# A change to a kernel

A Trainium2 kernel in Tile for eight cores. Each change is traced through the code before it is run; then its result is given, and at the end why.

## The inputs

From the reference program:

~~~python
D_MODEL = 1024
BATCH = 1
SEQ = 512
DEPTH = 1
N_META = 16
GLA_H = 4
GLA_DK = D_MODEL // 2 // GLA_H
GLA_DV = D_MODEL // GLA_H
GLA_LR = 16
GLA_TAU = 16.0
GLA_CHUNK = 64
DSA_H = 16
DSA_DH = D_MODEL // DSA_H
DSA_Q_LORA = D_MODEL // 4
DSA_KV_LAT = D_MODEL // 8
IDX_H = 8
IDX_D = 64
TOPK_MAX = 256
QBLK = 128
ML_H = 4
ML_DK = D_MODEL // 2 // ML_H
ML_DV = D_MODEL // ML_H
ML_CONV = 4
ML_CHUNK = 64
T5_BUCKETS = 32
T5_MAX_DIST = 128
D_FF = 4 * D_MODEL
EPS = 1e-6
NEG = -1e30
COL_SPLITS = (
    GLA_H * GLA_DK, GLA_H * GLA_DK, GLA_H * GLA_DV, GLA_H * GLA_DV, GLA_LR,
    DSA_Q_LORA, DSA_KV_LAT, IDX_D, IDX_H,
    ML_H * ML_DK, ML_H * ML_DK, ML_H * ML_DV, ML_H * ML_DV, ML_H, ML_H,
    D_MODEL, D_MODEL, D_MODEL,
)
N_COLS = sum(COL_SPLITS)
kernel_name = "hybrid_gla_dsa_mlstm_trunk"
~~~

The reference program's inputs, by name, type and shape, before any split over the cores:

~~~text
x: bfloat16 [1, 512, 1024]
meta_tokens: bfloat16 [16, 1024]
t5_bias: bfloat16 [32, 16]
g_pre_mix: bfloat16 [1, 1024]
w_in: bfloat16 [1, 1024, 9696]
b_in: bfloat16 [1, 9696]
w_gla_a2: bfloat16 [1, 16, 512]
b_gla_a: bfloat16 [1, 512]
g_gla_head: bfloat16 [1, 256]
w_br_gla: bfloat16 [1, 1024, 1024]
g_dsa_q: bfloat16 [1, 256]
w_dsa_uq: bfloat16 [1, 256, 2048]
w_idx_q: bfloat16 [1, 256, 512]
g_dsa_kv: bfloat16 [1, 128]
w_dsa_uv: bfloat16 [1, 16, 128, 64]
idx_ln_g: bfloat16 [1, 64]
idx_ln_b: bfloat16 [1, 64]
w_br_dsa: bfloat16 [1, 1024, 1024]
ml_conv: bfloat16 [1, 4, 1024]
ml_f_bias: bfloat16 [1, 4]
g_ml_head: bfloat16 [1, 256]
w_br_ml: bfloat16 [1, 1024, 1024]
w_out: bfloat16 [1, 1024, 1024]
g_post_mix: bfloat16 [1, 1024]
g_pre_mlp: bfloat16 [1, 1024]
w_up: bfloat16 [1, 1024, 4096]
w_down: bfloat16 [1, 4096, 1024]
g_post_mlp: bfloat16 [1, 1024]
~~~

## The kernel

This version passes the check below. Parts that the changes do not touch are left out, as marked.

~~~python
import math
import ml_dtypes
import numpy as np
import concourse.bass as bass
from concourse import mybir
BF = mybir.dt.bfloat16
F32 = mybir.dt.float32
AF = mybir.ActivationFunctionType
ALU = mybir.AluOpType
AX = mybir.AxisListType
GROUPS = [list(range(8))]
NEG = -1e30
EPS = 1e-6
O_GQ, O_GK, O_GV, O_GR, O_GA = 0, 512, 1024, 2048, 3072
# ... lines 15 to 20 stand in the diff
def input_shard_spec():
    return {
        "w_gla_a2": (None, None, ("core_a", "core_b")),
        "b_gla_a": (None, ("core_a", "core_b")),
        "g_gla_head": (None, "hbm"),
        "g_ml_head": (None, "hbm"),
        "ml_f_bias": (None, ("core_a", "core_b")),
# ... lines 28 to 30 left out
def _bucket(n):
    n = np.maximum(n, 0)
    nf = np.maximum(n, 1).astype(np.float32)
    v = np.log(nf / np.float32(16)) / np.float32(math.log(8.0)) * np.float32(16)
    large = np.minimum(16 + v.astype(np.int32), 31)
    return np.where(n < 16, n, large)
def _consts():
    bf, fp = {}, {}
    eye = np.eye(128, dtype=np.float32)
    bf["ident"] = eye
    rev = np.zeros((128, 128), np.float32)
# ... lines 42 to 50 left out
    bf["sel"] = sel.reshape(128, 256)
    idx = np.arange(128)
    s, t = idx[:, None], idx[None, :]
    tl = [(s <= t), (s > t)]
    for h in LEVELS:
# ... lines 56 to 58 left out
        tl.append(np.where(right, (s > mid) & (s <= t), (s > t) & (s <= mid)))
    bf["tl"] = np.concatenate([a.astype(np.float32) / 16 for a in tl], axis=1)
    p32, c32 = (idx % 32)[:, None], np.arange(32)[None, :]
# ... lines 62 to 66 left out
    bf["mc"] = np.concatenate([a.astype(np.float32) for a in mc], axis=1)
    bf["big"] = (s > t) * np.float32(1e30)
    oh = np.zeros((33, NJ), np.float32)
    n = 527 - np.arange(NJ)
    b = _bucket(n)
    for j in range(NJ):
        oh[b[j] if n[j] >= 0 else 32, j] = 1
    tlm = np.zeros((128, 16), np.float32)
# ... lines 75 to 80 stand in the diff
    dup[:64, :64] = np.eye(64)
    dup[:64, 64:] = np.eye(64)
    fp["dup"] = dup
    fp["dupi"] = np.ascontiguousarray(dup[:64].T)
    swap = np.zeros((128, 128), np.float32)
    swap[:64, 64:] = np.eye(64)
    swap[64:, :64] = np.eye(64)
    fp["swap"] = swap
    fp["pair"] = swap + eye
    fp["onesf"] = np.ones((128, 128), np.float32)
    fp["tri"] = (s <= t).astype(np.float32)
    tq = 16 + np.arange(512).reshape(8, 64, 1)
    sk = np.arange(528).reshape(1, 1, 528)
    causal = np.where(sk <= tq, -1e-30 * sk, NEG).astype(np.float32)
    return bf, fp, causal, oh
def _pack(d):
    off, cols = {}, []
    o = 0
    for k, v in d.items():
        off[k] = (o, v.shape[1])
        o += v.shape[1]
        cols.append(np.asarray(v, np.float32))
    return off, np.concatenate(cols, axis=1)
# ... lines 104 to 112 left out
    def rearrange(self, *a, **k):
        return Later(lambda: self.get().rearrange(*a, **k))
# ... lines 115 to 137 left out
def kernel(tc, ins, outs):
    nc = tc.nc
    rec = Recorder()
    V, S, G = rec.engine("DVE", nc.vector), rec.engine("ACT", nc.scalar), rec.engine("POOL", nc.gpsimd)
    PE, SY = rec.engine("PE", nc.tensor), rec.engine("SP", nc.sync)
# ... lines 143 to 150 left out
    win = ins["w_in"][0].rearrange("(k p) c -> p k c", p=128)
    b_in = ins["b_in"]
    with tc.sbuf_pool(name="sb", bufs=1) as p, tc.sbuf_pool(name="rot", bufs=2) as rp, \
# ... lines 154 to 156 left out
        def sb(shape, dt=BF, name=None):
            n = (math.prod(shape[1:]) * (4 if dt == F32 else 2) + 31) // 32 * 32
            segs = pools[0 if n <= 544 else 1]
            best = None
            for i in range(len(segs)):
                size, when, j = 0, 0, i
                while j < len(segs) and segs[j][2] is not None and size < n:
                    size += segs[j][1]
                    when = max(when, segs[j][2])
                    j += 1
                if size >= n and (best is None or when < best[0]):
                    best = (when, i, j)
            if best is None:
                print({k: v[1] for k, v in live.items()})
            assert best is not None, (name, n, [x[:2] for x in segs if x[2] is not None])
            _, i, j = best
            start, rest = segs[i][0], sum(x[1] for x in segs[i:j]) - n
            new = [[start, n, None]]
            if rest:
                new.append([start + n, rest, segs[j - 1][2]])
            segs[i:j] = new
            live[name] = (start, n)
            if PLACES is not None:
                PLACES.append((name, start, n))
            return p.tile(list(shape), dt, name=name, offset=start)
        live = {}
        def free(names):
            clock[0] += 1
            for nm in names.split():
                start = live.pop(nm)[0]
                for x in pools[0] + pools[1]:
                    if x[0] == start:
                        x[2] = clock[0]
        def rpt(shape, dt, name):
            return Later(lambda: rp.tile(shape, dt, name=name))
        def exchange_(dst, dv, src, how):
            with tc.collective(replica_groups=GROUPS, shared_outs=[dst], sems=1) as cc:
                (a,) = cc.sems
                i1 = cc.remote_dma_broadcast_einops(dv, src, remote_sem=a, **how)
# ... lines 196 to 198 left out
        def ps1(name="b1"):
            return Later(lambda: pp.tile([128, 512], F32, name=name, tag="b1", bufs=3))
        def pd2(name):
            return Later(lambda: pp.tile([128, 2, 512], F32, name=name, tag="d2", bufs=2))
        def pdt(name):
            return Later(lambda: pp.tile([128, 512], F32, name=name, tag="dt", bufs=1))
        pid = nc.sync.partition_id()
        hd = pid // 2
        S.preload_act_table_set("natural_log_exp_and_others")
        epst = sb([128, 1], F32, "epst")
        V.memset(epst[:], EPS)
        lnc = sb([128, 1], F32, "lnc")
        V.memset(lnc[:], math.log(0.25 * 128 ** -0.5))
        xo = sb([80, 1024], BF, "xo")
        SY.dma_start(out=xo[0:64, :], in_=ins["x"][0, bass.ds(pid * 64, 64), :])
        cb = sb([128, NB], BF, "cb")
        SY.dma_start(out=cb[:, 0:128], in_=d_b[:, 0:128])
        SY.dma_start(out=xo[64:80, :], in_=ins["meta_tokens"][:, :])
        def CB(k):
            return cb[:, boff[k][0]:boff[k][0] + boff[k][1]]
        rowt = [sb([8, 128], BF, "rowsa"), sb([8, 128], BF, "rowsb"), sb([64, 128], BF, "rowsc")]
# ... lines 220 to 222 left out
        def row(names, ap, w=128, g=2):
            k0 = rc[g]
            for nm, k in names:
                rn[nm] = (g, rc[g])
                rc[g] += k
            (SY if g == 2 else S).dma_start(out=rowt[g][k0:rc[g], 0:w], in_=ap)
# ... lines 229 to 236 stand in the diff
        row([("gdq", 2)], ins["g_dsa_q"][0].rearrange("(k p) -> k p", p=128), g=1)
        wdsa = sb([128, 8, 456], BF, "wdsa")
        for kk in range(0, 8, 4):
            SY.dma_start(out=wdsa[:, kk:kk + 4, :], in_=win[:, kk:kk + 4, O_DSA:O_DSA + 456])
        cf = sb([128, NF], F32, "cf")
        SY.dma_start(out=cf[:], in_=d_f[:, :])
        def CF(k):
# ... lines 244 to 249 stand in the diff
        SY.dma_start(out=cb[:, 128:NB], in_=d_b[:, 128:NB])
        t5 = sb([33, 16], BF, "t5")
        V.memset(t5[32:33, :], NEG)
        SY.dma_start(out=t5[0:32, :], in_=ins["t5_bias"][:, :])
        oh = sb([33, 592], BF, "oh")
# ... lines 255 to 262 stand in the diff
        ba2 = sb([1, 128], BF, "ba2")
        SY.dma_start(out=ba2[:], in_=ins["b_gla_a"][0:1, :])
        def wload(name, off, n=128):
            t = sb([128, 8, n], BF, name)
            SY.dma_start(out=t[:], in_=win[:, :, bass.ds(off, n)])
            return t
        wuq = sb([128, 2, 2048], BF, "wuq")
        wuv = sb([128, 16, 64], BF, "wuv")
        wv = sb([128, 8, 258], BF, "wv")
        SY.dma_start(out=wv[:, :, 0:128], in_=win[:, :, bass.ds(pid * 128 + O_GV, 128)])
# ... lines 273 to 283 stand in the diff
        row([("bgate", 3)], b_in[0, bass.ds(pid * 384 + O_GATE, 384)].rearrange("(k p) -> k p", p=128))
        row([("ggh", 1)], ins["g_gla_head"][0:1, :])
        row([("gmh", 1)], ins["g_ml_head"][0:1, :])
        row([("g2", 8)], ins["g_post_mix"][0].rearrange("(k p) -> k p", p=128))
        row([("g3", 8)], ins["g_pre_mlp"][0].rearrange("(k p) -> k p", p=128))
        wgk = wload("wgk", hd * 128 + O_GK)
        wgq = wload("wgq", hd * 128 + O_GQ)
        wmk = wload("wmk", hd * 128 + O_MK)
        wmq = wload("wmq", hd * 128 + O_MQ)
        ident, identf, ones, onesf = CB("ident"), CF("identf"), CB("ones"), CF("onesf")
        def mm(out, lhsT, rhs, start=True, stop=True, **kw):
            return PE.matmul(out, lhsT, rhs, start=start, stop=stop, **kw)
# ... lines 296 to 310 stand in the diff
            g, i = rn[name]
            return colt[g][0:np_, i + k:i + k + n]
        columns(0)
        g1 = col("g1", 0, 128, 8)
        junk = rpt([128, 1024], BF, name="junk")
        ss = sb([128, 8], F32, "ss")
# ... lines 317 to 324 stand in the diff
        pxo = pd2("pxo")
        for hf in range(2):
# ... lines 327 to 333 stand in the diff
            V.tensor_tensor(xlo[:, ks, :], val[:, ks, :], xhi[:, ks, :], op=ALU.subtract)
        for i in range(4):
            jn = rpt([128, 1024], BF, name="junk")
            S.activation(jn[:], xt[:, i, :], AF.Square, accum_out=ss[:, i:i + 1])
        rstd_(rs[:, 0:4], ss[:, 0:4], 1.0 / 1024)
        pz = pd2("pz")[:, 0, :]
# ... lines 340 to 349 stand in the diff
        S.activation(jk[0:64, :], zd[0:64, 0:256], AF.Square, scale=1.0 / 16, accum_out=st[0:64, 0:1])
        S.activation(jk[:, 0:128], zd[:, 256:384], AF.Square, scale=128 ** -0.5, accum_out=st[:, 1:2])
        bs = sb([80, 6], F32, "bs")
        ba = sb([80, 2], F32, "bagg")
        V.bn_stats(bs[:], zd[:, 384:448])
        V.bn_aggr(ba[:], bs[:])
        V.tensor_copy(st[:, 2:3], ba[:, 1:2])
        sr = sb([80, 4], F32, "sr")
        own_act = rstd_(sr[:, 0:3], st[:, 0:3], 1.0, 80)
        cqn = sb([64, 256], F32, "cqn")
        kvn = sb([80, 128], BF, "kvn")
        kin = sb([80, 2, 64], F32, "kin")
        V.tensor_scalar(kin[:], zd[:, 384:448].unsqueeze(1).to_broadcast([80, 2, 64]), ba[:, 0:1], sr[:, 2:3], op0=ALU.subtract, op1=ALU.mult)
        V.tensor_scalar(cqn[:], zd[0:64, 0:256], sr[0:64, 0:1], None, op0=ALU.mult)
        V.tensor_scalar(kvn[:], zd[:, 256:384], sr[:, 1:2], None, op0=ALU.mult)
        columns(1)
        ptk = pdt("ptk")
        mm(ptk[:, 0:80], kin[:].rearrange("p a d -> p (a d)"), identf[0:80, 0:80])
        own_pe = mm(ptk[:, 80:160], kvn[:], ident[0:80, 0:80])
        kf = sb([128, 80], F32, "kf")
        kp = sb([128, 80], BF, "kp")
        kvT = sb([128, 528], BF, "kvT")
        kiT = sb([128, 528], BF, "kiT")
        kko = sb([128, 2, 64], BF, "kko")
        V.tensor_scalar(kf[:], ptk[:, 0:80], col("lng"), col("lnb"), op0=ALU.mult, op1=ALU.add)
        V.tensor_scalar(kko[:, 1, :], ptk[:, 80:144], col("gkv"), None, op0=ALU.mult)
        V.tensor_copy(kp[:], kf[:])
        V.tensor_tensor(kp[64:128, :], kf[64:128, :], kp[64:128, :], op=ALU.subtract)
        own_dve = V.tensor_copy(kko[:, 0, :], kp[:, 0:64])
        kkr = sb([128, 8, 2, 64], BF, "kkr")
        exchange(kkr[:], kkr[:].rearrange("p r a t -> p r (a t)"), kko[:].rearrange("p a t -> p (a t)"), repeat="R p f -> S p R f")
        V.tensor_copy(kiT[:, 0:16], kp[:, 64:80])
        V.tensor_scalar(kvT[:, 0:16], ptk[:, 144:160], col("gkv"), None, op0=ALU.mult)
        ptq = pdt("ptq")
        for k in range(2):
            mm(ptq[:, k * 64:k * 64 + 64], cqn[:, k * 128:(k + 1) * 128], identf[0:64, 0:64])
        mm(ptq[:, 128:136], CF("dup")[0:64, :], zd[0:64, 448:456])
        cqT = sb([128, 2, 64], F32, "cqT")
        cqTb = sb([128, 2, 64], BF, "cqTb")
        cqTl = sb([128, 2, 64], BF, "cqTl")
        for k in range(2):
            S.activation(cqT[:, k, :], ptq[:, k * 64:k * 64 + 64], AF.Copy, scale=col("gdq", k))
        S.copy(cqTb[:], cqT[:])
        V.tensor_tensor(cqTl[:], cqT[:], cqTb[:], op=ALU.subtract)
        wsel = sb([128, 4], F32, "wsel")
        for h2 in range(2):
            V.tensor_copy(wsel[h2 * 64:h2 * 64 + 64, :],
                          ptq[h2 * 64:h2 * 64 + 64, 128:136].rearrange("p (j h) -> p j h", h=2)[:, :, h2])
        w2 = sb([128, 4, 64], F32, "w2")
        for j in range(4):
# ... lines 400 to 411 stand in the diff
            cs = slice(q * 256, q * 256 + 256)
            S.copy(qih[:, cs], pqi[:, cs])
# ... lines 414 to 420 stand in the diff
            pt = ps1("pxn")
            for i in range(4):
                mm(pt[:, i * 128:(i + 1) * 128], xt[:, i, k * 128:(k + 1) * 128], dg[:, i, :])
            if k % 2 == 0:
                V.tensor_scalar(xn[:, k, 16:528], pt[:], g1[:, k:k + 1], None, op0=ALU.mult)
            else:
                S.activation(xn[:, k, 16:528], pt[:], AF.Copy, scale=g1[:, k:k + 1])
# ... lines 428 to 433 left out
        SY.dma_start(out=dscr[:], in_=vb[:])
        bias = sb([128, 8, 528], BF, "bias")
        for h2 in range(2):
            base = dscr[h2:h2 + 1, :]
            SY.dma_start(out=bias[h2 * 64:h2 * 64 + 64, :, :],
                         in_=bass.AP(tensor=base.tensor, offset=base.offset, ap=[[1, 64], [2 * 592, 8], [1, 528]]))
        def hold(t):
            G.tensor_copy(t, kkr[0:1, 0, 0, 0:1])
        for ap in (wuq[0:1, 0, 0:1], wuv[0:1, 0, 0:1]):
            hold(ap)
        SY.dma_start(out=wuq[:], in_=ins["w_dsa_uq"][0].rearrange("(k p) c -> p k c", p=128))
        SY.dma_start(out=wuv[:], in_=ins["w_dsa_uv"][0].rearrange("h c d -> c h d"))
# ... lines 446 to 503 left out
        oT = sb([128, 16, 64], BF, "oT")
        selm = CB("sel").rearrange("p (x c) -> p x c", x=2)
        for j in range(8):
            pt = pd2("plg")
            for x in range(2):
                xs = slice(x * 264, (x + 1) * 264)
                mm(pt[:, x, 0:264], CB("rev"), bias[:, j, xs], start=True, stop=False)
# ... lines 511 to 516 left out
            S.activation(P[:].rearrange("p (x t) -> p x t", x=2), pt[:, :, 0:264], AF.Exp, bias=nm[:], accum_out=sm[:])
            V.reciprocal(sm[:], sm[:])
            dgr = rpt([128, 128], BF, name="dgr")
            V.tensor_scalar(dgr[:], ident, sm[:], None, op0=ALU.mult)
            ptt = pdt("ptt")
# ... lines 522 to 526 left out
            V.tensor_copy(PTs[:, 0:4, :].rearrange("p q t -> p (q t)"), ptt[:, 0:512])
            S.copy(PTs[0:16, 4, :], pt4)
            pol = pt[:, 0, 264:392]
            for q in range(4):
# ... lines 531 to 542 stand in the diff
                hold(wbr[0:1, bi, half * 4, 0:1])
                SY.dma_start(out=wbr[:, bi, half * 4:half * 4 + 4, :],
                             in_=ins[nm][0].rearrange("(k p) c -> p k c", p=128)[:, half * 4:half * 4 + 4, :])
        g4 = sb([128, 512], BF, "g4")
        hold(g4[0:1, 0:1])
        SY.dma_start(out=g4[:], in_=at(ins["g_post_mlp"][0:1, :], 0, [[512, 2], [0, 64], [1, 512]]))
        def zblock_x(w, c0=0, m=128):
            pt = ps1("pz1")
            for k in range(8):
                mm(pt[0:m, :], w[:, k, c0:c0 + m], xn[:, k, 16:528], start=(k == 0), stop=(k == 7))
            return pt
        pmt = ps1("pmeta")
        for q, (w, m) in enumerate(((wa, 16), (wgk, 128), (wmk, 128), (wmq, 128))):
            for k in range(8):
                mm(pmt[0:m, q * 16:q * 16 + 16], w[:, k, 0:m], xn[:, k, 0:16], start=(k == 0), stop=(k == 7))
        zmeta = sb([128, 64], F32, "zmeta")
# ... lines 559 to 576 stand in the diff
            S.activation(t[:], x, AF.Abs)
            S.activation(t[:], t[:], AF.Exp, scale=-1.0)
            S.activation(t[:], t[:], AF.Ln, bias=1.0)
# ... lines 580 to 592 stand in the diff
            m = 128 if i < 4 else 16
# ... lines 594 to 606 stand in the diff
        logsig(lfm[:], lifm[:, 1:2], (16, 1))
        lfp = sb([128, 4], F32, "lfp")
        G.memset(lfp[:, 0:1], 0.0)
        for i in range(3):
            V.tensor_tensor(lfp[:, i + 1:i + 2], lfp[:, i:i + 1], lf[:, i:i + 1], op=ALU.add)
        lfm4 = sb([16, 4], F32, "lfm4")
        V.tensor_copy(lfm4[:], lfm[:].to_broadcast([16, 4]))
        pb = ps1("pb")
        mm(pb[:, 0:4], CF("tri"), lf[:], start=True, stop=False)
        mm(pb[:, 0:4], onesf, lfp[:], start=False, stop=False)
        mm(pb[:, 0:4], onesf[0:16, :], lfm4[:], start=False, stop=True)
        mm(pb[0:16, 4:5], CF("tri")[0:16, 0:16], lfm[:])
# ... lines 619 to 622 left out
        V.tensor_tensor(acol[:], lif[:, :, 0], bcol[:], op=ALU.subtract)
        V.tensor_tensor(acolm[:], lifm[:, 0:1], pb[0:16, 4:5], op=ALU.subtract)
        par0, par1 = ps1("par0"), ps1("par1")
# ... lines 626 to 628 left out
        zrow = sb([1, 512], F32, "zrow")
        G.memset(zrow[:], 0.0)
        mrow = sb([1, 528], F32, "mrow")
# ... lines 632 to 640 left out
        mhi = sb([1, 512], BF, "mhi")
        mlo = sb([1, 512], BF, "mlo")
# ... lines 643 to 653 left out
        EM = sb([128, 4, 512], BF, "EM")
        EMm = sb([16, 512], BF, "EMm")
# ... lines 656 to 667 left out
        E1 = sb([128, 4, 512], BF, "E1")
# ... lines 669 to 672 left out
        for i in range(4):
            gi = gl[:, i * 128:(i + 1) * 128]
# ... lines 675 to 678 left out
        pt = ps1("pe")
# ... lines 680 to 682 left out
        pt = ps1("pem")
# ... lines 684 to 687 left out
        qc = sb([128, 4, 128], BF, "qc")
# ... lines 689 to 742 left out
        V.tensor_tensor(cmk[:, 0:4, :, :], PCs[0][:].rearrange("p (l i c) -> p l i c", l=4, i=4),
                        mc[:, 0:4, :].unsqueeze(2).to_broadcast([128, 4, 4, 32]), op=ALU.mult)
        V.tensor_tensor(cmk[:, 4, :, :], PCs[1][:, 0:128].rearrange("p (i c) -> p i c", i=4),
                        mc[:, 4:5, :].to_broadcast([128, 4, 32]), op=ALU.mult)
        csum = sb([128, 4, 32], F32, "csum")
        V.tensor_reduce(csum[:].rearrange("p i c -> p (i c)"), cmk[:].rearrange("p l i c -> p (i c) l"), AX.X, ALU.add)
        AT = sb([128, 4, 128], BF, "AT")
        S.copy(AT[:].rearrange("p i t -> p (i t)"), PA[:])
        for b in range(4):
            r = slice(b * 32, b * 32 + 32)
            V.tensor_tensor(AT[r, :, r], PA[r, :].rearrange("p (i t) -> p i t", i=4)[:, :, r], csum[r, :, :], op=ALU.add)
        free("E2 E3 Em gk gq K64 Q64 KQ cmk csum wgk wgq wv bv wa")
        pkt = ps1("pkt")
        for i in range(3):
            mm(pkt[:, i * 128:(i + 1) * 128], kh[:, i, :], ident)
        mm(pkt[0:16, 384:512], khm[:], ident)
        kt = sb([128, 512], BF, "kt")
        S.copy(kt[:, 0:384], pkt[:, 0:384])
        S.copy(kt[0:16, 384:512], pkt[0:16, 384:512])
        free("kh khm")
        St = sb([128, 4, 128], F32, "St")
        Sb_ = sb([128, 4, 128], BF, "Stb")
# ... lines 765 to 780 stand in the diff
        for i in range(4):
            G.tensor_scalar(dcv[:, i, :], ident, col("cvq", i), None, op0=ALU.mult)
            G.tensor_scalar(dcv[:, 4 + i, :], ident, col("cvk", i), None, op0=ALU.mult)
        zq = sb([128, 531], BF, "zq")
        zk = sb([128, 531], BF, "zk")
        G.memset(zq[:, 0:3], 0.0)
        G.memset(zk[:, 0:3], 0.0)
        for w, z, bn, eng in ((wmk, zk, "bmk", 0), (wmq, zq, "bmq", 1)):
            pt = zblock_x(w)
            V.tensor_scalar(z[:, 3:19], zmeta[:, 32 + eng * 16:48 + eng * 16], col(bn), None, op0=ALU.add)
            if eng == 0:
                S.activation(z[:, 19:531], pt[:], AF.Identity, bias=col(bn))
            else:
                V.tensor_scalar(z[:, 19:531], pt[:], col(bn), None, op0=ALU.add)
        mk = sb([128, 528], BF, "mk")
        mq = sb([128, 512], BF, "mq")
        pck, pckm = ps1("pck"), ps1("pckm")
        for i in range(4):
            mm(pck[:], dcv[:, 4 + i, :], zk[:, 16 + i:528 + i], start=(i == 0), stop=(i == 3))
        for i in range(4):
            mm(pckm[:, 0:16], dcv[:, 4 + i, :], zk[:, i:16 + i], start=(i == 0), stop=(i == 3))
        pcq = ps1("pcq")
        for i in range(4):
            mm(pcq[:], dcv[:, i, :], zq[:, 16 + i:528 + i], start=(i == 0), stop=(i == 3))
        th = sb([128, 528], BF, "th")
        S.activation(th[:, 0:16], pckm[:, 0:16], AF.Tanh, scale=0.5)
        S.activation(th[:, 16:528], pck[:], AF.Tanh, scale=0.5)
        V.scalar_tensor_tensor(mk[:, 0:16], th[:, 0:16], 1.0, pckm[:, 0:16], op0=ALU.add, op1=ALU.mult)
        V.scalar_tensor_tensor(mk[:, 16:528], th[:, 16:528], 1.0, pck[:], op0=ALU.add, op1=ALU.mult)
        thq = sb([128, 512], BF, "thq")
        S.activation(thq[:], pcq[:], AF.Tanh, scale=0.5)
        V.scalar_tensor_tensor(mq[:], thq[:], 1.0, pcq[:], op0=ALU.add, op1=ALU.mult)
        PT = sb([128, 4, 512], BF, "PTm")
        PTm = sb([16, 512], BF, "PTmm")
        pt = ps1("psm")
        mm(pt[0:16, :], mk[:, 0:16], mq[:])
        V.tensor_tensor(PTm[:], pt[0:16, :], EMm[:], op=ALU.mult)
        for j in range(4):
            pt = ps1("psm")
            mm(pt[:, j * 128:], mk[:, 16 + j * 128:16 + (j + 1) * 128], mq[:, j * 128:])
            V.tensor_tensor(PT[:, j, j * 128:], pt[:, j * 128:], EM[:, j, j * 128:], op=ALU.mult)
        den = sb([128, 4], F32, "den")
        hm = sb([128, 4, 128], BF, "hm")
# ... lines 824 to 832 stand in the diff
            V.tensor_tensor(dn[:], dn[:], den[:, i:i + 1], op=ALU.max)
            V.tensor_tensor(dn[:], dn[:], emc[:, i:i + 1], op=ALU.max)
            V.reciprocal(dn[:], dn[:])
            S.activation(hm[:, i, :], pt[:, 0:128], AF.Copy, scale=dn[:])
        pt = ps1("phT")
        for i in range(4):
# ... lines 839 to 846 stand in the diff
                t = sb([128, w], BF, f"{name}{k}")
                SY.dma_start(out=t[:], in_=src[k * 128:(k + 1) * 128, :])
                ts_.append(t)
            return ts_
        wout = wrows("wout", ins["w_out"][0], 8, 1024)
        wup = wrows("wup", ins["w_up"][0], 8, 512)
        wdn = wrows("wdn", ins["w_down"][0], 4, 1024)
        xTo = sb([128, 8, 64], BF, "xTo")
        pt = ps1("pxr")
        for k in range(8):
            mm(pt[:, k * 64:(k + 1) * 64], xo[0:64, k * 128:(k + 1) * 128], ident[0:64, 0:64])
        S.copy(xTo[:].rearrange("p k t -> p (k t)"), pt[:])
# ... lines 859 to 865 left out
        rgt = sb([128, 24, 64], BF, "rgt")
        sro = sb([128, 8, 2, 64], BF, "sro")
        rro = sb([128, 8, 2, 64], BF, "rro")
        for gi in range(5):
            if gi < 3:
# ... lines 871 to 885 left out
        for dst, src in ((rgt, sgt), (rro, sro)):
            dv = dst[:].rearrange("p (r g) t -> p r (g t)", r=8) if dst is rgt else dst[:].rearrange("p r g t -> p r (g t)")
            exchange(dst[:], dv, src[:].rearrange("p s g t -> p s (g t)"), rearrange="R p S f -> S p R f")
# ... lines 889 to 892 left out
        free("xn wgr wmo wgt sgt sro")
        free("bias wuq wuv qT kiT kvT kvs cm sc wk0 wk1 top mxs mxr smk oT vb oh t5 w2 xo")
        tail_set = S.preload_act_table_set("natural_log_exp_and_others")
        def headnorm(x, gate, name):
            sq = sb([128, 8, 64], BF, name + "sq")
            S.activation(sq[:], x[:], AF.Square)
            pt = ps1("pss")
            sqv = sq[:].rearrange("p (h u) t -> p h u t", u=2)
            for u in range(2):
                mm(pt[:, 0:256].rearrange("p (h t) -> p h t", h=4), ones, sqv[:, :, u, :], start=(u == 0), stop=(u == 1))
            r = sb([128, 256], F32, name + "r")
            rstd_(r[:], pt[:, 0:256], 1.0 / 256)
# ... lines 905 to 908 left out
                V.tensor_tensor(o[:].rearrange("p (h u) t -> p h u t", u=2)[:, :, u, :],
                                xg[:].rearrange("p (h u) t -> p h u t", u=2)[:, :, u, :],
                                r[:].rearrange("p (h t) -> p h t", h=4), op=ALU.mult)
# ... lines 912 to 932 stand in the diff
            S.activation(sq[:].rearrange("p m t -> p (m t)"), src, AF.Square)
            pt = ps1("pss2")
            for m in range(8):
                mm(pt[:, 0:64], ones, sq[:, m, :], start=(m == 0), stop=(m == 7))
            r = sb([128, 64], F32, name + "r")
            rstd_(r[:], pt[:, 0:64], 1.0 / 1024)
            return r
        def bc_t(r):
# ... lines 941 to 966 stand in the diff
            if f % 2 == 0:
                pup = pd2("pup")
            pt = pup[:, f % 2, :]
            for k in range(8):
                mm(pt.rearrange("p (r t) -> p r t", r=8), wup[k][:, f * 128:(f + 1) * 128], x2v[:, :, k, :], start=(k == 0), stop=(k == 7))
            ur = rpt([128, 512], BF, name="ur")
# ... lines 973 to 996 stand in the diff
        S.activation(yq[:], py[:], AF.Square, accum_out=ys[:])
# ... lines 998 to 1004 stand in the diff
        frs = []
        for q in range(2):
            cs = slice(q * 256, q * 256 + 256)
            V.scalar_tensor_tensor(fin[:, q, :], yg[:, cs], yr[:], h1t[:, cs], op0=ALU.mult, op1=ALU.add)
# ... lines 1009 to 1011 left out
        for q in range(2):
            for hf in range(2):
                c0 = hf * 512 + q * 256
                (SY if hf == 0 else S).dma_start(
                    out=outs[0][0].rearrange("(r t) d -> t r d", t=64)[:, :, c0:c0 + 256],
                    in_=frs[q][hf * 64:hf * 64 + 64, :, :])
        with tc.manual_schedule():
            rec.issue(ORDER or range(len(rec.ops)), SEEN)
~~~

## The check

Each version is built for the chip and then run in the instruction-level simulator with its race detector on. The run must end, and the outputs must be finite and agree with the reference within bounds. A version can fail by a data race, a semaphore race, a deadlock, NaN or inf, wrong values, a read of memory that it has not written, or a refusal by the build. The simulator fills memory that was never written with NaN and refuses most reads of bytes that still belong to an earlier tile. Tile gives a tile its slot at its first write; tiles of one tag take their slots in the order in which the code first writes them, while other ready work may be reordered; a deadlock over slots is found when the kernel is built.

## Change 1, to the kernel above

~~~diff
--- before.py
+++ after.py
@@ -15,6 +15,7 @@
 O_DSA = 3088
 O_MQ, O_MK, O_MV, O_MO, O_MI, O_MF = 3544, 4056, 4568, 5592, 6616, 6620
 O_GATE = 6624
+NA = 6
 LEVELS = (64, 32, 16, 8, 4, 2, 1)
 NJ = 1040
 SB_BYTES, SMALL = 182 * 1024, 10 * 1024
@@ -75,6 +76,11 @@
     for a in range(16):
         tlm[a + 1:16, a] = 1 / 16
     bf["tlm"] = tlm
+    rep = np.zeros((128, 128), np.float32)
+    for g in range(4):
+        for i in range(16):
+            rep[i, g * 32 + i] = 1
+    bf["rep"] = rep
     bf["ones"] = np.ones((128, 128), np.float32)
     fp["identf"] = eye
     dup = np.zeros((128, 128), np.float32)
@@ -229,8 +235,8 @@
         def at(ap, extra, pattern):
             return bass.AP(tensor=ap.tensor, offset=ap.offset + extra, ap=pattern)
         row([("g1", 8)], ins["g_pre_mix"][0].rearrange("(k p) -> k p", p=128), g=0)
-        bdsa = sb([1, 456], BF, "bdsa")
-        S.dma_start(out=bdsa[:], in_=b_in[0:1, O_DSA:O_DSA + 456])
+        bdsa = sb([80, 456], BF, "bdsa")
+        S.dma_start(out=bdsa[:], in_=at(b_in[0:1, O_DSA:O_DSA + 456], 0, [[0, 80], [1, 456]]))
         row([("lng", 1)], at(ins["idx_ln_g"][0:1, :], 0, [[0, 2], [1, 64]]), g=1)
         row([("lnb", 1)], at(ins["idx_ln_b"][0:1, :], 0, [[0, 2], [1, 64]]), g=1)
         row([("gkv", 1)], ins["g_dsa_kv"][0:1, :], g=1)
@@ -244,6 +250,8 @@
             return cf[:, foff[k][0]:foff[k][0] + foff[k][1]]
         widq = sb([128, 2, 512], BF, "widq")
         SY.dma_start(out=widq[:], in_=ins["w_idx_q"][0].rearrange("(k p) c -> p k c", p=128))
+        widd = sb([128, 16, 2, 64], BF, "widd")
+        G.tensor_copy(widd[:], widq[:].rearrange("p k (h d) -> p (k h) d", h=8).unsqueeze(2).to_broadcast([128, 16, 2, 64]))
         xt = sb([128, 4, 1024], BF, "xt")
         for i in range(4):
             SY.dma_start(out=xt[:, i, :], in_=ins["x"][0, i * 128:(i + 1) * 128, :])
@@ -255,8 +263,9 @@
         SY.dma_start(out=oh[:], in_=d_oh[:, bass.ds(448 - pid * 64, 592)])
         cm = sb([64, 528], F32, "cm")
         SY.dma_start(out=cm[:], in_=d_c[bass.ds(pid, 1), :, :].rearrange("a p s -> (a p) s"))
-        wa = sb([128, 8, 16], BF, "wa")
-        SY.dma_start(out=wa[:], in_=win[:, :, O_GA:O_GA + 16])
+        wa = sb([128, 8, 32], BF, "wa")
+        G.memset(wa[:], 0.0)
+        SY.dma_start(out=wa[:, :, 0:16], in_=win[:, :, O_GA:O_GA + 16])
         row([("ba", 1)], b_in[0:1, O_GA:O_GA + 16], w=16)
         wa2 = sb([16, 128], BF, "wa2")
         SY.dma_start(out=wa2[:], in_=ins["w_gla_a2"][0])
@@ -273,11 +282,14 @@
         SY.dma_start(out=wv[:, :, 128:256], in_=win[:, :, bass.ds(pid * 128 + O_MV, 128)])
         SY.dma_start(out=wv[:, :, 256:257], in_=win[:, :, bass.ds(hd + O_MI, 1)])
         SY.dma_start(out=wv[:, :, 257:258], in_=win[:, :, bass.ds(hd + O_MF, 1)])
-        bv = sb([1, 258], BF, "bv")
-        SY.dma_start(out=bv[:, 0:256], in_=at(b_in[0:1, bass.ds(pid * 128 + O_GV, 128)], 0, [[0, 1], [O_MV - O_GV, 2], [1, 128]]))
-        SY.dma_start(out=bv[:, 256:258], in_=at(b_in[0:1, bass.ds(hd + O_MI, 1)], 0, [[0, 1], [4, 2]]))
-        fb = sb([1, 1], BF, "fb")
-        SY.dma_start(out=fb[:], in_=ins["ml_f_bias"][0:1, :])
+        bv = sb([128, 258], BF, "bv")
+        SY.dma_start(out=bv[:, 0:256], in_=at(b_in[0:1, bass.ds(pid * 128 + O_GV, 128)], 0, [[0, 128], [O_MV - O_GV, 2], [1, 128]]))
+        SY.dma_start(out=bv[:, 256:258], in_=at(b_in[0:1, bass.ds(hd + O_MI, 1)], 0, [[0, 128], [4, 2]]))
+        fb = sb([128, 1], BF, "fb")
+        SY.dma_start(out=fb[:], in_=at(ins["ml_f_bias"][0:1, :], 0, [[0, 128], [1, 1]]))
+        bvf = sb([128, 2], F32, "bvf")
+        G.tensor_copy(bvf[:, 0:1], bv[:, 256:257])
+        G.tensor_tensor(bvf[:, 1:2], bv[:, 257:258], fb[:], op=ALU.add)
         row([("cvq", 4), ("cvk", 4)], at(ins["ml_conv"][0, 0:1, bass.ds(hd * 128, 128)], 0, [[512, 2], [1024, 4], [1, 128]]))
         row([("bgq", 1), ("bgk", 1), ("bmq", 1), ("bmk", 1)], at(b_in[0:1, bass.ds(hd * 128, 128)], 0, [[O_MQ, 2], [512, 2], [1, 128]]))
         row([("bgr", 1), ("bmo", 1)], at(b_in[0:1, bass.ds(pid * 128 + O_GR, 128)], 0, [[O_MO - O_GR, 2], [1, 128]]))
@@ -296,15 +308,17 @@
         def rstd_(out, ssq, scale, np_=128):
             S.activation(out, ssq, AF.Ln, scale=scale, bias=epst[0:np_, :])
             return S.activation(out, out, AF.Exp, scale=-0.5)
+        wtile = sb([128, 512], BF, "wtile")
+        V.memset(wtile[:], 1.0)
         wrm = pdt("warm")
-        for i in range(20):
-            mm(wrm[:, 0:128], ident, ident)
+        for i in range(12):
+            mm(wrm[:], wtile[:, 0:128], wtile[:])
         wsink = sb([128, 1], F32, "wsink")
         V.tensor_copy(wsink[:], wrm[:, 0:1])
         colt = [sb([128, 8], F32, "cola"), sb([128, 8], F32, "colb"), sb([128, 64], F32, "colc")]
         def columns(g):
             n = (8, 8, 64)[g]
-            pr = pdt("pr") if g < 2 else ps1("pr")
+            pr = pdt("pra") if g < 2 else ps1("pr")
             mm(pr[:, 0:n], rowt[g][:], ident[0:n, 0:n])
             V.tensor_copy(colt[g][:], pr[:, 0:n])
         def col(name, k=0, np_=128, n=1):
@@ -317,8 +331,8 @@
         rs = sb([128, 8], F32, "rs")
         S.activation(junk[0:80, :], xo[:], AF.Square, accum_out=ss[0:80, 4:5])
         rstd_(rs[0:80, 4:5], ss[0:80, 4:5], 1.0 / 1024, 80)
-        dgo = sb([80, 80], BF, "dgo")
-        V.tensor_scalar(dgo[:], ident[0:80, 0:80], rs[0:80, 4:5], None, op0=ALU.mult)
+        dgo = sb([80, 16], BF, "dgo")
+        V.tensor_scalar(dgo[64:80, :], ident[64:80, 64:80], rs[64:80, 4:5], None, op0=ALU.mult)
         val = sb([128, 8, 80], F32, "val")
         xhi = sb([128, 8, 80], BF, "xhi")
         xlo = sb([128, 8, 80], BF, "xlo")
@@ -327,7 +341,7 @@
             pt = pxo[:, hf, :]
             ks = slice(hf * 4, hf * 4 + 4)
             for k in range(4):
-                mm(pt[:, k * 80:(k + 1) * 80], xo[:, (hf * 4 + k) * 128:(hf * 4 + k + 1) * 128], dgo[:])
+                mm(pt[:, k * 80:(k + 1) * 80], xo[:, (hf * 4 + k) * 128:(hf * 4 + k + 1) * 128], ident[0:80, 0:80])
             V.tensor_tensor(val[:, ks, :], pt[:, 0:320].rearrange("p (k t) -> p k t", k=4),
                             g1[:, ks].unsqueeze(2).to_broadcast([128, 4, 80]), op=ALU.mult)
             S.copy(xhi[:, ks, :], val[:, ks, :])
@@ -340,10 +354,9 @@
         for k in range(8):
             mm(pz[0:80, 0:456], xhi[:, k, :], wdsa[:, k, :], start=(k == 0), stop=False)
         for k in range(8):
-            mm(pz[0:80, 0:456], xlo[:, k, :], wdsa[:, k, :], start=False, stop=False)
-        pz_last = mm(pz[0:80, 0:456], ones[0:1, 0:80], bdsa[:], start=False, stop=True)
+            mm(pz[0:80, 0:456], xlo[:, k, :], wdsa[:, k, :], start=False, stop=(k == 7))
         zd = sb([80, 456], F32, "zd")
-        S.copy(zd[:], pz[0:80, 0:456])
+        V.scalar_tensor_tensor(zd[:], pz[0:80, 0:456], rs[0:80, 4:5], bdsa[:], op0=ALU.mult, op1=ALU.add)
         st = sb([80, 4], F32, "st")
         jk = rpt([80, 256], F32, name="jk")
         V.memset(st[:], 1.0)
@@ -400,12 +413,11 @@
             G.tensor_scalar(w2[:, j, :], CF("dupi"), wsel[:, j:j + 1], None, op0=ALU.mult)
         pqi = pd2("pqi")[:, 0, :]
         for h in range(8):
-            for half in range(2):
-                o = pqi[half * 64:half * 64 + 64, h * 64:h * 64 + 64]
-                wq = widq[:, :, h * 64:h * 64 + 64]
-                for k in range(2):
-                    mm(o, wq[:, k, :], cqTb[:, k, :], start=(k == 0), stop=False, skip_group_check=True)
-                    mm(o, wq[:, k, :], cqTl[:, k, :], start=False, stop=(k == 1), skip_group_check=True)
+            o = pqi[:, h * 64:h * 64 + 64]
+            for k in range(2):
+                wq = widd[:, k * 8 + h, :, :].rearrange("p a d -> p (a d)")
+                mm(o, wq, cqTb[:, k, :], start=(k == 0), stop=False)
+                mm(o, wq, cqTl[:, k, :], start=False, stop=(k == 1))
         qih = sb([128, 512], BF, "qih")
         qil = sb([128, 512], BF, "qil")
         for q in range(2):
@@ -414,7 +426,11 @@
             V.tensor_tensor(qil[:, cs], pqi[:, cs], qih[:, cs], op=ALU.subtract)
         xn = sb([128, 8, 528], BF, "xn")
         dg = sb([128, 4, 128], BF, "dg")
-        G.tensor_copy(xn[:, :, 0:16], xhi[:, :, 64:80])
+        pxm = ps1("pxm")
+        for k in range(8):
+            mm(pxm[:, k * 16:k * 16 + 16], xo[64:80, k * 128:(k + 1) * 128], dgo[64:80, :])
+        V.tensor_tensor(xn[:, :, 0:16], pxm[:, 0:128].rearrange("p (k t) -> p k t", k=8),
+                        g1.unsqueeze(2).to_broadcast([128, 8, 16]), op=ALU.mult)
         for i in range(4):
             V.tensor_scalar(dg[:, i, :], ident, rs[:, i:i + 1], None, op0=ALU.mult)
         for k in range(8):
@@ -531,12 +547,12 @@
                 mm(pol, kvs[:, q, :], PTs[:, q, :], start=(q == 0), stop=False)
             mm(pol, kvs[0:16, 4, :], PTs[0:16, 4, :], start=False, stop=True)
             S.copy(oT[:, 2 * j:2 * j + 2, :].rearrange("p h t -> p (h t)"), pol)
-        puv = pdt("puv")
-        for h in range(16):
-            mm(puv[(h % 2) * 64:(h % 2) * 64 + 64, (h // 2) * 64:(h // 2) * 64 + 64], wuv[:, h, :], oT[:, h, :], skip_group_check=True)
         odsa = sb([128, 8, 64], BF, "odsa")
-        S.copy(odsa[:].rearrange("p j t -> p (j t)"), puv[:])
-        free("xt val xhi xlo wdsa bdsa zd cqn kvn kin kf kp kko kkr widq cqT cqTl dg dgo rowsa rowsb wsel sr st bs bagg qih qil")
+        for pu, j0, j1 in ((ps1("puva"), 0, NA), (pdt("puv"), NA, 8)):
+            for h in range(2 * j0, 2 * j1):
+                mm(pu[(h % 2) * 64:(h % 2) * 64 + 64, (h // 2) * 64:(h // 2) * 64 + 64], wuv[:, h, :], oT[:, h, :], skip_group_check=True)
+            S.copy(odsa[:, j0:j1, :].rearrange("p j t -> p (j t)"), pu[:, j0 * 64:j1 * 64])
+        free("xt val xhi xlo wdsa bdsa zd cqn kvn kin kf kp kko kkr widq widd wtile cqT cqTl dg dgo rowsa rowsb wsel sr st bs bagg qih qil")
         wbr = sb([128, 3, 8, 1024], BF, "wbr")
         for bi, nm in enumerate(("w_br_gla", "w_br_ml", "w_br_dsa")):
             for half in range(2):
@@ -559,18 +575,25 @@
         V.tensor_copy(zmeta[0:16, 0:16], pmt[0:16, 0:16])
         V.tensor_copy(zmeta[:, 16:64], pmt[:, 16:64])
         columns(2)
-        pa = zblock_x(wa, 0, 16)
-        aT = sb([16, 528], BF, "aT")
-        V.tensor_scalar(aT[:, 16:528], pa[0:16, :], col("ba", 0, 16), None, op0=ALU.add)
-        V.tensor_scalar(aT[:, 0:16], zmeta[0:16, 0:16], col("ba", 0, 16), None, op0=ALU.add)
+        pw2 = ps1("pw2")
+        mm(pw2[:, 0:128], CB("rep")[0:16, :], wa2[:])
+        wa2r = sb([128, 128], BF, "wa2r")
+        V.tensor_copy(wa2r[:], pw2[:, 0:128])
+        pa = ps1("pa")
+        for k in range(8):
+            g = k % 4
+            mm(pa[g * 32:g * 32 + 32, :], wa[:, k, :], xn[:, k, 16:528], start=(k < 4), stop=(k >= 4), skip_group_check=True)
+        aT = sb([128, 528], BF, "aT")
+        V.tensor_scalar(aT[:, 16:528], pa[:], col("ba"), None, op0=ALU.add)
+        V.tensor_scalar(aT[0:16, 0:16], zmeta[0:16, 0:16], col("ba", 0, 16), None, op0=ALU.add)
         gl = sb([128, 512], BF, "gl")
         glm = sb([16, 128], BF, "glm")
         pg = ps1("pg")
         pgm = ps1("pgm")
         for i in range(4):
-            mm(pg[:, i * 128:(i + 1) * 128], aT[:, 16 + i * 128:16 + (i + 1) * 128], wa2[:], start=True, stop=False)
+            mm(pg[:, i * 128:(i + 1) * 128], aT[:, 16 + i * 128:16 + (i + 1) * 128], wa2r[:], start=True, stop=False)
             mm(pg[:, i * 128:(i + 1) * 128], ones[0:1, :], ba2[:], start=False, stop=True)
-        mm(pgm[0:16, 0:128], aT[:, 0:16], wa2[:], start=True, stop=False)
+        mm(pgm[0:16, 0:128], aT[0:16, 0:16], wa2[:], start=True, stop=False)
         mm(pgm[0:16, 0:128], ones[0:1, 0:16], ba2[:], start=False, stop=True)
         def logsig(out, x, shape):
             t = rpt(list(shape), F32, name="lsg")
@@ -580,13 +603,10 @@
             V.scalar_tensor_tensor(out, x, 0.0, t[:], op0=ALU.min, op1=ALU.subtract)
         logsig(gl[:], pg[:], (128, 512))
         logsig(glm[:], pgm[0:16, 0:128], (16, 128))
-        bfb = sb([1, 1], BF, "bfb")
-        vg = sb([128, 4, 128], BF, "vg")
-        vm = sb([128, 4, 129], BF, "vm")
-        vgm = sb([16, 128], BF, "vgm")
-        vmm = sb([16, 129], BF, "vmm")
-        G.memset(vm[:, :, 128:129], 1.0)
-        G.memset(vmm[:, 128:129], 1.0)
+        vc = sb([128, 4, 257], BF, "vc")
+        vcm = sb([16, 257], BF, "vcm")
+        G.memset(vc[:, :, 256:257], 1.0)
+        G.memset(vcm[:, 256:257], 1.0)
         lif = sb([128, 4, 2], F32, "lif")
         lifm = sb([16, 2], F32, "lifm")
         for i in range(5):
@@ -594,13 +614,9 @@
             sl = slice(16 + i * 128, 16 + (i + 1) * 128) if i < 4 else slice(0, 16)
             pt = ps1("pv")
             for k in range(8):
-                mm(pt[0:m, 0:258], xn[:, k, sl], wv[:, k, :], start=(k == 0), stop=False)
-            mm(pt[0:m, 0:258], ones[0:1, 0:m], bv[:], start=False, stop=False)
-            mm(pt[0:m, 257:258], ones[0:1, 0:m], fb[:], start=False, stop=True)
-            d0, d1, d2 = (vg[:, i, :], vm[:, i, 0:128], lif[:, i, :]) if i < 4 else (vgm[:], vmm[:, 0:128], lifm[:])
-            S.copy(d0, pt[0:m, 0:128])
-            V.tensor_copy(d1, pt[0:m, 128:256])
-            V.tensor_copy(d2, pt[0:m, 256:258])
+                mm(pt[0:m, 0:258], xn[:, k, sl], wv[:, k, :], start=(k == 0), stop=(k == 7))
+            V.tensor_tensor(lif[:, i, :] if i < 4 else lifm[:], pt[0:m, 256:258], bvf[0:m, :], op=ALU.add)
+            V.tensor_tensor(vc[:, i, 0:256] if i < 4 else vcm[:, 0:256], pt[0:m, 0:256], bv[0:m, 0:256], op=ALU.add)
         lf = sb([128, 4], F32, "lf")
         lfm = sb([16, 1], F32, "lfm")
         logsig(lf[:], lif[:, :, 1], (128, 4))
@@ -765,16 +781,16 @@
         for i in range(4):
             pst = ps1("pst")
             if i == 0:
-                mm(pst[:, 0:128], kt[0:16, 384:512], vgm[:])
+                mm(pst[:, 0:128], kt[0:16, 384:512], vcm[:, 0:128])
                 V.tensor_copy(St[:, 0, :], pst[:, 0:128])
             else:
-                mm(pst[:, 0:128], kt[:, (i - 1) * 128:i * 128], vg[:, i - 1, :])
+                mm(pst[:, 0:128], kt[:, (i - 1) * 128:i * 128], vc[:, i - 1, 0:128])
                 V.scalar_tensor_tensor(St[:, i, :], St[:, i - 1, :], E1[:, i - 1, 127:128], pst[:, 0:128], op0=ALU.mult, op1=ALU.add)
             G.tensor_copy(Sb_[:, i, :], St[:, i, :])
         po = ps1("po")
         for i in range(4):
             mm(po[:, i * 128:(i + 1) * 128], Sb_[:, i, :], qc[:, i, :], start=True, stop=False)
-            mm(po[:, i * 128:(i + 1) * 128], vg[:, i, :], AT[:, i, :], start=False, stop=True)
+            mm(po[:, i * 128:(i + 1) * 128], vc[:, i, 0:128], AT[:, i, :], start=False, stop=True)
         og_s = sb([128, 512], BF, "og_s")
         V.tensor_copy(og_s[:], po[:])
         dcv = sb([128, 8, 128], BF, "dcv")
@@ -824,9 +840,9 @@
         for i in range(4):
             pt = ps1("pnum")
             ti = slice(i * 128, (i + 1) * 128)
-            mm(pt[:, 0:129], PTm[:, ti], vmm[:], start=True, stop=False)
+            mm(pt[:, 0:129], PTm[:, ti], vcm[:, 128:257], start=True, stop=False)
             for j in range(i + 1):
-                mm(pt[:, 0:129], PT[:, j, ti], vm[:, j, :], start=False, stop=(j == i))
+                mm(pt[:, 0:129], PT[:, j, ti], vc[:, j, 128:257], start=False, stop=(j == i))
             V.tensor_copy(den[:, i:i + 1], pt[:, 128:129])
             dn = rpt([128, 1], F32, name="dn")
             V.tensor_scalar(dn[:], den[:, i:i + 1], -1.0, None, op0=ALU.mult)
@@ -839,8 +855,8 @@
             mm(pt[:, i * 128:(i + 1) * 128], hm[:, i, :], ident)
         hm_s = sb([128, 512], BF, "hm_s")
         V.tensor_copy(hm_s[:], pt[:])
-        free("gl glm aT wa2 ba2 vg vgm E1 qc kt St Stb AT")
-        free("dcv zq zk mk mq th thq PTm PTmm EM EMm vm vmm wmk wmq hm mrow zrow mhi mlo")
+        free("gl glm aT wa2 wa2r ba2 E1 qc kt St Stb AT")
+        free("dcv zq zk mk mq th thq PTm PTmm EM EMm vc vcm wmk wmq hm mrow zrow mhi mlo")
         def wrows(name, src, n, w):
             ts_ = []
             for k in range(n):
@@ -912,21 +928,22 @@
             return o
         ogn = headnorm(rog, rro[:, :, 0, :], "hg")
         omn = headnorm(rhm, rro[:, :, 1, :], "hm2")
-        def proj(w, x):
+        def proj(w, x, k0=0, k1=8):
             pt = ps1("pproj")
             for m in range(8):
-                for k in range(8):
-                    mm(pt[:, m * 64:(m + 1) * 64], w(k)[:, m * 128:(m + 1) * 128], x[:, k, :], start=(k == 0), stop=(k == 7))
+                for k in range(k0, k1):
+                    mm(pt[:, m * 64:(m + 1) * 64], w(k)[:, m * 128:(m + 1) * 128], x[:, k, :], start=(k == k0), stop=(k == k1 - 1))
             return pt
         ts = []
-        for bi, (x, gi) in enumerate(((ogn, 0), (omn, 2), (odsa, 1))):
-            pt = proj(lambda k: wbr[:, bi, k, :], x)
-            t = sb([128, 512], F32, f"mx{bi}")
+        for qi, (bi, x, gi, k0, k1) in enumerate(((0, ogn, 0, 0, 8), (1, omn, 2, 0, 8), (2, odsa, 1, 0, NA), (2, odsa, 1, NA, 8))):
+            pt = proj(lambda k: wbr[:, bi, k, :], x, k0, k1)
+            t = sb([128, 512], F32, f"mx{qi}")
             V.tensor_tensor(t[:], pt[:], rgt[:, gi * 8:gi * 8 + 8, :].rearrange("p m t -> p (m t)"), op=ALU.mult)
             ts.append(t)
         G.tensor_tensor(ts[0][:], ts[0][:], ts[1][:], op=ALU.add)
+        G.tensor_tensor(ts[0][:], ts[0][:], ts[2][:], op=ALU.add)
         mixT = sb([128, 8, 64], BF, "mixT")
-        V.tensor_tensor(mixT[:].rearrange("p m t -> p (m t)"), ts[0][:], ts[2][:], op=ALU.add)
+        V.tensor_tensor(mixT[:].rearrange("p m t -> p (m t)"), ts[0][:], ts[3][:], op=ALU.add)
         pw = proj(lambda k: wout[k], mixT)
         def sumsq(src, name):
             sq = sb([128, 8, 64], BF, name + "sq")
@@ -941,26 +958,41 @@
             return r[:].unsqueeze(1).to_broadcast([128, 8, 64])
         def bc_g(name):
             return col(name, 0, 128, 8).unsqueeze(2).to_broadcast([128, 8, 64])
+        g23 = sb([128, 8], F32, "g23")
+        G.tensor_tensor(g23[:], col("g2", 0, 128, 8), col("g3", 0, 128, 8), op=ALU.mult)
+        xg3f = sb([128, 8, 64], F32, "xg3f")
+        G.tensor_tensor(xg3f[:], xTo[:], bc_g("g3"), op=ALU.mult)
         r1 = sumsq(pw[:], "n1")
-        pwg = sb([128, 8, 64], F32, "pwg")
-        V.tensor_tensor(pwg[:], pw[:].rearrange("p (m t) -> p m t", m=8), bc_g("g2"), op=ALU.mult)
-        V.tensor_tensor(pwg[:], pwg[:], bc_t(r1), op=ALU.mult)
-        h1 = sb([128, 8, 64], F32, "h1")
-        V.tensor_tensor(h1[:], pwg[:], xTo[:], op=ALU.add)
-        r2 = sumsq(h1[:].rearrange("p m t -> p (m t)"), "n2")
-        h1g = sb([128, 8, 64], F32, "h1g")
-        V.tensor_tensor(h1g[:], h1[:], bc_g("g3"), op=ALU.mult)
+        pv3 = pw[:].rearrange("p (m t) -> p m t", m=8)
+        pwx = sb([128, 8, 64], F32, "pwx")
+        V.tensor_tensor(pwx[:], pv3, g23[:].unsqueeze(2).to_broadcast([128, 8, 64]), op=ALU.mult)
+        V.tensor_tensor(pwx[:], pwx[:], bc_t(r1), op=ALU.mult)
         x2 = sb([128, 8, 64], BF, "x2")
-        V.tensor_tensor(x2[:], h1g[:], bc_t(r2), op=ALU.mult)
+        V.tensor_tensor(x2[:], pwx[:], xg3f[:], op=ALU.add)
         x2a = sb([128, 8, 512], BF, "x2a")
         exchange(x2a[:], x2a[:], x2[:].rearrange("p m t -> p (m t)"), repeat="R p f -> S p R f")
+        h1 = sb([128, 8, 64], F32, "h1")
+        V.tensor_tensor(h1[:], pv3, bc_g("g2"), op=ALU.mult)
+        V.tensor_tensor(h1[:], h1[:], bc_t(r1), op=ALU.mult)
+        V.tensor_tensor(h1[:], h1[:], xTo[:], op=ALU.add)
         ph = ps1("ph")
         for hf in range(2):
             for m in range(4):
                 mm(ph[hf * 64:hf * 64 + 64, m * 128:(m + 1) * 128], h1[:, hf * 4 + m, :], identf, skip_group_check=True)
         h1t = sb([128, 512], F32, "h1t")
         S.copy(h1t[:], ph[:])
-        free("wbr rgt rro mx0 mx1 mx2 mixT pwg h1g x2")
+        hq = sb([128, 512], BF, "hq")
+        hs = sb([128, 1], F32, "hs")
+        S.activation(hq[:], h1t[:], AF.Square, accum_out=hs[:])
+        phs = ps1("phs")
+        mm(phs[:, 0:1], CF("pair"), hs[:])
+        lr2 = sb([128, 1], F32, "lr2")
+        S.activation(lr2[:], phs[:, 0:1], AF.Ln, scale=1.0 / 1024, bias=epst[:])
+        V.tensor_scalar(lr2[:], lr2[:], -1.0, None, op0=ALU.mult)
+        r24 = sb([128, 1], F32, "r24")
+        S.activation(r24[:], lr2[:], AF.Exp, scale=2.0)
+        V.tensor_scalar(r24[:], r24[:], 1.0 / 1024, None, op0=ALU.mult)
+        free("wbr rgt rro mx0 mx1 mx2 mx3 mixT pwx x2")
         u = sb([128, 4, 512], BF, "u")
         x2v = x2a[:].rearrange("p r (m t) -> p r m t", m=8)
         for f in range(4):
@@ -973,24 +1005,26 @@
             S.activation(ur[:], pt, AF.Relu)
             V.tensor_tensor(u[:, f, :], ur[:], ur[:], op=ALU.mult)
         py = ps1("py")
-        for hf in range(2):
-            pd = sb([128, 8, 4, 64], BF, f"pd{hf}")
-            rd = sb([128, 8, 256], BF, f"rd{hf}")
-            for m in range(4):
+        for qi, (m0, m1) in enumerate(((0, 4), (4, 6), (6, 8))):
+            n = m1 - m0
+            pd = sb([128, 8, n, 64], BF, f"pd{qi}")
+            rd = sb([128, 8, n * 64], BF, f"rd{qi}")
+            for m in range(m0, m1):
                 if m % 2 == 0:
                     pdn = pd2("pdn")
                 pt = pdn[:, m % 2, :]
                 for f in range(4):
-                    mm(pt, wdn[f][:, (hf * 4 + m) * 128:(hf * 4 + m + 1) * 128], u[:, f, :], start=(f == 0), stop=(f == 3))
+                    mm(pt, wdn[f][:, m * 128:(m + 1) * 128], u[:, f, :], start=(f == 0), stop=(f == 3))
                 src = pt.rearrange("p (s t) -> p s t", s=8)
                 if m % 2 == 0:
-                    S.copy(pd[:, :, m, :], src)
+                    S.copy(pd[:, :, m - m0, :], src)
                 else:
-                    V.tensor_copy(pd[:, :, m, :], src)
+                    V.tensor_copy(pd[:, :, m - m0, :], src)
             exchange(rd[:], rd[:], pd[:].rearrange("p s m t -> p s (m t)"), rearrange="R p S f -> S p R f")
-            for m in range(4):
+            for m in range(m0, m1):
+                hf = m // 4
                 for r in range(8):
-                    mm(py[hf * 64:hf * 64 + 64, m * 128:(m + 1) * 128], rd[:, r, m * 64:m * 64 + 64], ident,
+                    mm(py[hf * 64:hf * 64 + 64, (m % 4) * 128:(m % 4 + 1) * 128], rd[:, r, (m - m0) * 64:(m - m0) * 64 + 64], ident,
                        start=(r == 0), stop=(r == 7), skip_group_check=True)
         yq = sb([128, 512], BF, "yq")
         ys = sb([128, 1], F32, "ys")
@@ -998,7 +1032,8 @@
         pys = ps1("pys")
         mm(pys[:, 0:1], CF("pair"), ys[:])
         yr = sb([128, 1], F32, "yr")
-        rstd_(yr[:], pys[:, 0:1], 1.0 / 1024)
+        S.activation(yr[:], pys[:, 0:1], AF.Ln, scale=r24[:], bias=epst[:])
+        S.activation(yr[:], yr[:], AF.Exp, scale=-0.5, bias=lr2[:])
         yg = sb([128, 512], F32, "yg")
         V.tensor_tensor(yg[:], py[:], g4[:], op=ALU.mult)
         fin = sb([128, 2, 256], BF, "fin")
~~~

### Trace

1. Hunks in order.
- Constants: `NA = 6`, and a bf16 constant `rep` [128,128].
- `bdsa` becomes [80,456], loaded by a stride-0 DMA.
- `widd` [128,16,2,64] is a GpSimd copy of `widq`. `wa` grows to 32 columns with a memset. `bv` and `fb` get 128 rows, and `bvf` is new.
- Warm-up uses `wtile`. `pra` is a renamed `dt` tile.
- `dgo` becomes [80,16]. `pxo` uses the plain identity, and `zd` takes scale and bias on VectorE.
- `pqi` uses 128-wide weights. `xn[:, :, 0:16]` comes from a new `b1` tile `pxm`.
- `puva` (`b1`) and `puv` (`dt`) split the head outputs.
- `pa` uses four 32-column tiles. `wa2r` is new, and `vc`/`vcm` replace four tiles.
- The projection is split at NA, and `x2` loses its norm. `hs`, `lr2` and `r24` are new, and the `pd`/`rd` exchange has three parts.

2. Does delayed scaling keep `zd`? Before, the `dgo` diagonal scaled `val`. Now `val = x*g1`, and `scalar_tensor_tensor(zd, pz, rs[0:80,4:5], bdsa, mult, add)` scales by token, which is the partition of `pz`. The 16 matmuls still stop once, at `k == 7` of the `xlo` loop. One input is PSUM, one SBUF, and the scalar starts in quadrant 0 like `bdsa`. `rs[0:80,4:5]` is written by `rstd_` earlier. The algebra holds.

3. Meta tokens still need the scale in `xn`. `dgo[64:80, :]` is `ident[64:80, 64:80] * rs[64:80]`, and only those rows are read. The matmul takes `xo[64:80, ...]` and `dgo[64:80, :]`, both from partition 64, a legal row tile by the Trainium skill's TensorE page. Do two row tiles meet in one bank? All eight writes to `pxm` use row tile 64, at columns 0, 16, ..., 112, and the read covers `0:128`. A `b1` slot passes on only after its reader. No collision appears.

4. `widd`: `(k h)` index `k*8+h` runs 0 to 15, and each [64] block is doubled. The weight `widd[:, k*8+h]` is [128,128], so output partition `a*64+d` holds the same value the two half loops wrote. For h = 0, 3 and 7 the columns are 0, 192 and 448. Each group starts at the first matmul of k=0 and stops at the last of k=1 before the next starts, so a later `first_mm` clears only bits of finished groups. It reads right.

5. `pa`: k=0..3 start quadrants 0..3, and k=4..7 add to the same quadrants. Four groups are open in one bank, but the skill's PSUM page makes zero regions per bank × quadrant, so no start clears another group's bits. These are column tiles with K=128, and that page allows column tiles in one bank on disjoint partitions. Partition 96 is a listed tile start.

6. Are all 128 rows of `aT[:, 16:528]` sound? Rows g*32+16.. of `pa` are zero because `wa` is memset before the DMA writes `0:16`. `wa2r` row g*32+i is `wa2[i]` and the rest are zero, so the product sums the four partial sums. The bias is `col("ba")` over 128 partitions, but its row was loaded with `w=16`. What is in columns 16..127 of that row?
If it were unwritten, `columns(g)` would already read it: its matmul takes the whole `rowt[g][:]` tile, and the passing code would fail by a read of memory that it has not written. So those bytes are written. Lines 220 to 222, which presumably set them, are left out. Only zero makes rows 32..47 add nothing, and the value is not printed.

7. `aT[0:16, 0:16]` is the only written part of the first 16 columns, and `pgm` reads just that with the 16-row `wa2`. The `pmt` matmul takes `w[:, k, 0:16]` of `wa`. Neither reads unwritten bytes.

8. `vc`: columns 0:128 are the GLA values, 128:256 the mLSTM values, and 256 is ones by `G.memset(vc[:, :, 256:257], 1.0)`. `pst` reads `0:128`, and `pnum` reads `128:257`, giving 129 columns with the denominator last. `bvf` column 0 is the input-gate bias and column 1 is forget bias plus `fb`, as the two old ones-row matmuls gave. GpSimd reads only SBUF here. The DMA pattern `[[0,128],[3544,2],[1,128]]` fills 256 columns, and `[4,2]` spans O_MI to O_MF. Names close.

9. Head split: h = 0..11 goes to `puva` columns 0..383, and h = 12..15 to `puv` columns 384..511. The copies use `j0*64:j1*64`. The third projection uses k=0..5 and the fourth 6..7, each with its own start and stop. `ts[0]` gathers 0, 1 and 2 on GpSimd and 3 on VectorE. All are SBUF.

10. Is the missing r2 restored? `x2` is now h1*g3, so y' = y/r2² after relu and square. `lr2 = -ln(mean+eps)`, so exp(lr2) = r2², and `r24 = exp(2*lr2)/1024` = r2⁴/1024. `yr = exp(-0.5*ln(r24*S + eps) + lr2)` is the exact norm times r2². Layout: `hs` comes from `h1t`, partition hf*64+t, and `pair` adds both halves, the same partitions as `py`. bf16 range is ample. All functions stay with ln and exp; no shown line adds another anchor.

11. `b1` slots at the tail: `pw` lives until `h1`, `pss2` is short, `ph` takes the third slot. `phs` needs a slot that `pw` or `pss2` has given back, and both last readers precede the matmul of `ph`. `py` lives on while `pys` has another slot. No cycle.

12. `pd`/`rd` exchange: m in 0..3, 4..5, 6..7. For m=5, `pd` index is 1, `pdn` slice 1, and py half is 1 with columns 128..255; for m=7 columns are 384..511. `pdn` is taken at m = 0, 2, 4, 6. Each part has fresh `pd{qi}` and `rd{qi}`, and each exchange its own collective. All cores run the same sequence, so no core waits for a step that a peer placed later.

13. Frees: `widd`, `wtile`, `wa2r`, `vc`, `vcm`, `mx3` and `pwx` are each allocated before their pop, and `pwg`, `h1g`, `vg` and `vm` are gone from the lists. The early growth is about 5 KiB (`widd` 4096, `wtile` 1024); the total cannot be formed from the printed lines. `pz_last` has no printed reader.

14. Weighing: no certain fault is found. The riskiest new access is `col("ba")` over 128 partitions. The full read in `columns(2)` closes unwritten bytes, and a zero fill, not printed, would close the value. Space and unseen uses of removed names remain smaller risks. The forecast is a pass, with wrong values as the next candidate.

Verdict before the run: it passes the check (chance of passing: 77 in 100).

### Result

The version passed the check.

## Why change 1 passed

A near version was refused by the build:

~~~text
AssertionError: matmul: the stationary operand (lhsT) lowers to [[1024, 128], [0, 2], [1, 64]], which must be a [K, M] pattern with exactly one free dimension (got 3 dims including the partition dim); slice or rearrange lhsT so its free dims merge (the compiler back end: "RHS AP can only have one free dimension")
~~~

From that version to this one:

~~~diff
--- before.py
+++ after.py
@@ -251,4 +251,6 @@
         widq = sb([128, 2, 512], BF, "widq")
         SY.dma_start(out=widq[:], in_=ins["w_idx_q"][0].rearrange("(k p) c -> p k c", p=128))
+        widd = sb([128, 16, 2, 64], BF, "widd")
+        G.tensor_copy(widd[:], widq[:].rearrange("p k (h d) -> p (k h) d", h=8).unsqueeze(2).to_broadcast([128, 16, 2, 64]))
         xt = sb([128, 4, 1024], BF, "xt")
         for i in range(4):
@@ -414,5 +416,5 @@
             o = pqi[:, h * 64:h * 64 + 64]
             for k in range(2):
-                wq = widq[:, k, h * 64:h * 64 + 64].unsqueeze(1).to_broadcast([128, 2, 64])
+                wq = widd[:, k * 8 + h, :, :].rearrange("p a d -> p (a d)")
                 mm(o, wq, cqTb[:, k, :], start=(k == 0), stop=False)
                 mm(o, wq, cqTl[:, k, :], start=False, stop=(k == 1))
@@ -551,5 +553,5 @@
                 mm(pu[(h % 2) * 64:(h % 2) * 64 + 64, (h // 2) * 64:(h // 2) * 64 + 64], wuv[:, h, :], oT[:, h, :], skip_group_check=True)
             S.copy(odsa[:, j0:j1, :].rearrange("p j t -> p (j t)"), pu[:, j0 * 64:j1 * 64])
-        free("xt val xhi xlo wdsa bdsa zd cqn kvn kin kf kp kko kkr widq cqT cqTl dg dgo rowsa rowsb wsel sr st bs bagg qih qil")
+        free("xt val xhi xlo wdsa bdsa zd cqn kvn kin kf kp kko kkr widq widd wtile cqT cqTl dg dgo rowsa rowsb wsel sr st bs bagg qih qil")
         wbr = sb([128, 3, 8, 1024], BF, "wbr")
         for bi, nm in enumerate(("w_br_gla", "w_br_ml", "w_br_dsa")):
~~~

The place where this could most easily have broken is the new 128-wide query weight. Merging the two half loops requires a stationary operand that holds the same 64 columns twice.

The near version built it as a view: `wq = widq[:, k, h * 64:h * 64 + 64].unsqueeze(1).to_broadcast([128, 2, 64])`. Per the message, that lowers to `[[1024, 128], [0, 2], [1, 64]]`. A repeat step of 0 cannot merge with a step of 1, so two free dims remain. The rule that decides the case comes from the message: lhsT must have exactly one free dimension.

Here the repeat is put into memory by `G.tensor_copy(widd[:], ...to_broadcast([128, 16, 2, 64]))`, where the broadcast is only the copy's source. Then `widd[:, k * 8 + h, :, :].rearrange("p a d -> p (a d)")` has steps 64 and 1 with counts 2 and 64, which merge into one run of 128.

The index is right: `(k h)` with h=8 gives `k * 8 + h`, 0 to 15, so output partition a*64+d gets column d of head h for both a. The copy comes after the `widq` load, and `widd` is freed only after `pqi` in the code.

On a chip. No chip run of this version is shown, and a pass in the simulator leaves that open.

The trace in hindsight. The forecast was right. Step 4 is the deciding one: its index, its doubled layout and its group order recount correctly. It calls the weight [128,128] without asking whether the pattern has one free dim, which is the rule that the near version broke; the rearranged contiguous slice meets it. 

Step 6 rested on the left-out lines for the `ba` row. The pass makes a zero fill there likely, since stray values would enter `gl` through rows 32 to 47, 64 to 79 and 96 to 111. Step 12 leaned on an `exchange` that is only partly printed. Step 13 left the space total open: `widd` 4096 and `wtile` 1024 make 5120 bytes, and the build found room.

To carry over. When two half-width matmuls are merged by repeating the weight, check that lhsT still lowers to one free dimension: a stride-0 repeat does not merge with unit steps, while a materialised contiguous copy does.
